# A change to a kernel

A Trainium2 kernel in raw Bass. Each change is traced through the code before it is run; then its result is given, and at the end why.

## The inputs

From the reference program:

~~~python
D_MODEL = 1024
BATCH = 1
SEQ = 256
DEPTH = 2
HEAD_DIM = 64
MIX_HALF = D_MODEL // 2
SGU_GROUPS = 4
SGU_WIDTH = MIX_HALF
SGU_GROUP_DIM = SGU_WIDTH // SGU_GROUPS
CHUNK = 128
DIFF_HEADS = MIX_HALF // (2 * HEAD_DIM)
DIFF_QK = DIFF_HEADS * 2 * HEAD_DIM
DIFF_V = DIFF_HEADS * 2 * HEAD_DIM
Q_BLOCK = 128
DIL_PAIRS = ((128, 1), (512, 4), (2048, 16))
DIL_GROUPS = len(DIL_PAIRS)
DIL_HEADS = MIX_HALF // HEAD_DIM
DIL_WIDTH = DIL_HEADS * HEAD_DIM
WIN_BLOCK = 128
CONV_WIDTH = MIX_HALF
CONV_K = 31
EVEN_IN = 2 * SGU_WIDTH + 2 * DIFF_QK + DIFF_V
ODD_IN = 2 * DIL_GROUPS * DIL_WIDTH + DIL_WIDTH + 2 * CONV_WIDTH
MIX_OUT = SGU_WIDTH + DIFF_V
N_EVEN = (DEPTH + 1) // 2
N_ODD = DEPTH // 2
N_EXPERTS = 16
N_EXPERT_GROUPS = 4
EXPERTS_PER_GROUP = N_EXPERTS // N_EXPERT_GROUPS
TOP_K = 2
EXPERT_FF = D_MODEL // 2
RMS_EPS = 1e-6
LN_EPS = 1e-5
kernel_name = 'hybrid_sgu_diffattn_dilated_conformer_moe'
~~~

The reference program's inputs, by name, type and shape:

~~~text
x: float32 [1, 256, 1024]
c: float32 [1, 1024]
norm1_g: float32 [2, 1024]
norm2_g: float32 [2, 1024]
ada_w: float32 [2, 1024, 6144]
ada_b: float32 [2, 6144]
ev_w_in: float32 [1, 1024, 2560]
ev_w_out: float32 [1, 1024, 1024]
sgu_ln_g: float32 [1, 512]
sgu_ln_b: float32 [1, 512]
sgu_w: float32 [1, 4, 128, 128]
sgu_b: float32 [1, 4, 128]
lam_q1: float32 [1, 64]
lam_k1: float32 [1, 64]
lam_q2: float32 [1, 64]
lam_k2: float32 [1, 64]
diff_subln_g: float32 [1, 128]
od_w_in: float32 [1, 1024, 4608]
od_w_out: float32 [1, 1024, 1024]
conv_w: float32 [1, 31, 512]
conv_b: float32 [1, 512]
conv_ln_g: float32 [1, 512]
conv_ln_b: float32 [1, 512]
router_w: float32 [1024, 16]
router_b: float32 [16]
moe_w_gu: float32 [2, 16, 1024, 1024]
moe_w_down: float32 [2, 16, 512, 1024]
final_g: float32 [1024]
~~~

## The kernel

This version passes the check below. Parts that the changes do not touch are left out, as marked.

~~~python
from contextlib import ExitStack
import concourse.bass as bass
from concourse import mybir
ALU = mybir.AluOpType
ACT = mybir.ActivationFunctionType
AX = mybir.AxisListType.X
F32 = mybir.dt.float32
F32R = mybir.dt.float32r
I32 = mybir.dt.int32
P = 128
D = 1024
KC = D // P
T = 2
PANELS = 7
POS = 16
BLOCKS = POS + 1
SLOTS = 64
W = 512
# ... lines 19 to 22 left out
C_C, C_NG, C_ADAB, C_CONVB, C_CLG, C_CLB = 0, 8, 40, 136, 140, 144
# ... lines 24 to 26 left out
C_ALL = C_RW + KC * 16
R_LNG, R_LNB, R_SUBG, R_LAM, R_RB = 0, 512, 1024, 1152, 1408
R_ALL = R_RB
EV_ORDER = [("v", 512), ("q", 1024), ("k", 1536), ("vd", 2048), ("u", 0)]
# ... lines 31 to 75 stand in the diff
       [("in", "gate"), ("ada", 4), ("in", "a"), ("ada", 5), ("in", "v"), ("ada", 6), ("ada", 7)]
       + [("in", n) for n, _ in OD_ORDER[3:7]] + [("ada", 8), ("in", "q2"), ("in", "k2"), ("ada", 9), ("ada", 10),
                                               ("ada", 11), ("out", 0), ("out", 1)]]
BODY = [body_items(True), body_items(False)]
PRE_AT = [0, len(PRE[0]) + len(BODY[0])]
# ... lines 81 to 83 left out
        self.slot = at % PANELS
        self.before = at // PANELS
        self.landed = 16 * (self.before + 1)
        self.done = self.before + 1
# ... lines 88 to 110 left out
def trunk(nc, x, cols, rows, router_b, ada_w, ev_w_in, ev_w_out, sgu_w, od_w_in, od_w_out, w_gu, w_down,
          final_g, out):
    ctx = ExitStack()
    with ctx:
        def sb(name, shape, dt=F32):
            return ctx.enter_context(nc.sbuf_tensor(name, shape, dt))
        def sem(name):
            return ctx.enter_context(nc.semaphore(name))
        ring = sb("ring", [P, PANELS, KC * W])
        xs = sb("xs", [P, T, D])
        xh = sb("xh", [P, T, D])
        hT = sb("hT", [P, KC, T * P])
        gb = sb("gb", [P, 2, D])
        col = sb("col", [P, C_ALL])
        ident = sb("ident", [P, P])
        ones = sb("ones", [P, P])
        tri = sb("tri", [P, P])
        dist = sb("dist", [P, 4, 2 * P])
# ... lines 129 to 136 stand in the diff
            return ring[:, s, :].rearrange("p (c n) -> p c n", c=KC)
        def view(off, *dims, base=scr):
# ... lines 139 to 144 stand in the diff
            if len(dims) == 3:
                v = v.rearrange("p (a b c) -> p a b c", a=dims[0], b=dims[1])
            return v
# ... lines 148 to 154 stand in the diff
        qscale = sm(96, 4)
        lamrow = sm(100, 8)
# ... lines 157 to 182 left out
        sel6 = sm(734, 6)
# ... lines 184 to 191 left out
        sc = [view(8192, 512), view(8704, 512)]
        pT = [view(9216, 512), view(9728, 512)]
        oo = view(10240, 512)
        row = view(10752, R_ALL)
        qz = [view(0, 4, 256), view(3072, 4, 256)]
# ... lines 197 to 226 stand in the diff
            "x_in", "cols_in", "rows_in", "rb_in", "fg_in", "sguw_in"))
        out_sem = sem("out_stored")
        const_step, consts, dist_i, dist_done, sguw_masked = (sem(n) for n in (
            "const_step", "consts", "dist_i", "dist_done", "sguw_masked"))
        cact_ready = sem("cact_ready")
        ada_step = sem("ada_step")
        dve_step = sem("dve_step")
        x_ready, ssq_ready, pow_done, xh_ready, xT_ready = (sem(n) for n in (
            "x_ready", "ssq_ready", "pow_done", "xh_ready", "xT_ready"))
        hT_dve, hT_act = sem("hT_dve"), sem("hT_act")
        turn_full, turn_free = sem("turn_full"), sem("turn_free")
        misc_full, misc_free = sem("misc_full"), sem("misc_free")
        fill_act = [sem("fill_act0"), sem("fill_act1")]
        fill_dve = [sem("fill_dve0"), sem("fill_dve1")]
        score_done, score_out, p_ready, a_ready, lam_part = (sem(n) for n in (
            "score_done", "score_out", "p_ready", "a_ready", "lam_part"))
        lam_exp = sem("lam_exp")
        vn_ready, sgu_mixed, aout_ready, bout_ready = (sem(n) for n in (
            "vn_ready", "sgu_mixed", "aout_ready", "bout_ready"))
        sq_ready, conv_ready, xc_ready, xn_ready, dout_ready, ediff_ready, e_ready, cout_ready = (sem(n) for n in (
            "sq_ready", "conv_ready", "xc_ready", "xn_ready", "dout_ready", "ediff_ready", "e_ready", "cout_ready"))
        conv_step = sem("conv_step")
        lgm_ready, pr_ready, oh_ready, flag_ready = (sem(n) for n in ("lgm_ready", "pr_ready", "oh_ready", "flag_ready"))
        p_built, sil_ready, act_ready, y_out, tail_full, tail_free = (sem(n) for n in (
            "p_built", "sil_ready", "act_ready", "y_out", "tail_full", "tail_free"))
        ov_in = [sem(f"over_in{l}") for l in range(2)]
        ov_pe = [sem(f"over_pe{l}") for l in range(2)]
# ... lines 254 to 259 stand in the diff
        pow_asked = sem("pow_asked")
        half_step = sem("half_step")
        qz_zero = sem("qz_zero")
        diag_ready = sem("diag_ready")
# ... lines 264 to 268 left out
        dn_v = [w_down[l].rearrange("e (c p) m -> e p c m", p=P) for l in range(2)]
        def rows4(s):
# ... lines 271 to 276 stand in the diff
                 [("in", n, h) for n, _ in OD_ORDER for h in range(2)] + [("out", j, t) for j in range(2) for t in range(2)]]
        DVE_EMPTIES = [{"k", "vd", 0, 1}, {"a", 0, 1}]
        def emptied(l, f):
            mine = FILLS[l][f][1] in DVE_EMPTIES[l]
            n = sum((FILLS[l][g][1] in DVE_EMPTIES[l]) == mine for g in range(f + 1))
            return (fill_dve if mine else fill_act)[l], n
        def wait_fill(eng, l, f):
            pl = pre_place(l, FILLS[l][f][:2])
            eng.wait_ge(panel_done[pl.slot], pl.done)
# ... lines 286 to 289 left out
        def _(sp):
            def load(pl, dst, src, wait):
                if wait:
                    sp.wait_ge(panel_done[pl.slot], pl.before)
                sp.dma_start(dst, src).then_inc(panel_in[pl.slot], 16)
            def load_pre(l):
                offs = dict(EV_ORDER if l == 0 else OD_ORDER)
                for k, (kind, n) in enumerate(PRE[l]):
                    pl = Place(PRE_AT[l] + k)
                    if kind == "ada":
                        src = ada_v[l][n // 4, n % 4]
                    elif kind == "in":
                        src = (ev_v if l == 0 else od_v)[:, :, offs[n]:offs[n] + W]
                    else:
                        src = out_v[l][:, :, n * W:(n + 1) * W]
                    load(pl, panel(pl.slot), src, PRE_AT[l] + k >= PANELS)
                    if l == 0 and k == 3:
                        sp.dma_start(sgw, sgu_w[0].rearrange("g t s -> t g s")).then_inc(sguw_in, 16)
                        sp.dma_start(rb_row[:, :], router_b.partition_broadcast(P)).then_inc(rb_in, 16)
            def load_body(l):
                e = 0
                for kind, k in BODY[l]:
                    pl = body_place(l, (kind, k))
# ... lines 313 to 315 left out
                    if kind == "X":
                        before = e
                        if k < 2:
                            e = k
                        else:
                            if k == 2:
# ... lines 322 to 328 stand in the diff
            def overflow(l):
                sp.wait_ge(flag_ready, l + 1)
                over = sp.value_load(flag[0:1, l:l + 1])
                with sp.If(over > 0):
                    end = BODY_AT[l] + len(BODY[l])
                    for at in range(end - PANELS, end):
                        sp.wait_ge(panel_done[at % PANELS], at // PANELS + 1)
                    with sp.Fori(0, POS) as e:
                        sp.wait_ge(ov_pe[l], e * 15 + 1)
                        sp.dma_start(rows4(0), gu_v[l][0, e]).then_inc(ov_in[l], 16)
                        sp.dma_start(rows4(1), gu_v[l][1, e]).then_inc(ov_in[l], 16)
                        sp.dma_start(rows4(2), dn_v[l][e]).then_inc(ov_in[l], 16)
                    sp.wait_ge(ov_pe[l], 15 * POS)
# ... lines 342 to 398 left out
        def _(pe):
# ... lines 400 to 448 left out
            def fill(l, f):
                p = f // 2
                kind, name, _ = FILLS[l][f]
                pl = pre_place(l, (kind, name))
# ... lines 453 to 459 left out
                x_part, w = (mixT if kind == "out" else hT), panel(pl.slot)
# ... lines 461 to 478 left out
            def attention(l, g, between):
                base = 6 * (g if l == 0 else g + 1)
# ... lines 481 to 531 left out
            def even():
                base = 0
# ... lines 534 to 611 left out
            def route(l):
# ... lines 613 to 622 left out
                pe.matmul(bank[7][:, 16:32], tri[:, :], oh1[:, 1, :], start=False, stop=True)
# ... lines 624 to 635 stand in the diff
                    for u in range(2):
                        for m in range(2):
                            ins = pe.matmul(b[64 * m:64 * m + 64, 256 * u:256 * u + 256], h[:, c, :],
                                            w[:, c, 512 * u + 256 * m:512 * u + 256 * m + 256],
                                            start=(first and c == 0 and u == 0), stop=(last and c == 3),
                                            skip_group_check=True)
                return ins
# ... lines 643 to 653 left out
            def slots_T(b, p, ks):
                for k in ks:
                    for t in range(T):
# ... lines 657 to 659 left out
            def scatter_part(p, k, y, t, m, first, last):
# ... lines 661 to 694 stand in the diff
                def turn_act(b):
                    pe.wait_ge(act_ready, nth(l, b))
                    act_T(fill_t("T", b), act_t[b % 2]).then_inc(t_full, 1)
                def result(b):
                    pl = body_place(l, ("D", position(b)))
# ... lines 700 to 706 stand in the diff
                        pe.wait_ge(t_free, t_at(l, "PT", b // 2))
                    for t in range(T):
                        for m in range(2):
# ... lines 710 to 733 stand in the diff
                        pe.wait_ge(panel_done[pl.slot], pl.done)
                        for m in range(4):
                            ins = pe.matmul(tb[:, m:m + 1], acc_experts[a % 2][:, m * P:(m + 1) * P], ones[:, 0:1],
                                            start=True, stop=True)
                        ins.then_inc(t_full, 1)
# ... lines 739 to 742 left out
            def overflow(l):
                pe.wait_ge(flag_ready, l + 1)
                over = pe.value_load(flag[0:1, l:l + 1])
                with pe.If(over > 0):
                    pe.wait_ge(tail_free, 4 * (l + 1))
                    with pe.Fori(0, POS) as e:
                        d = e * 21
# ... lines 750 to 758 stand in the diff
                            gate_up(bank[0], hg[0][:, 4:8, 0:SLOTS], rows4(1), False, True).then_inc(ov_pe[l], 1)
                            pe.wait_ge(ov_dve[l], d + (7 * q + 4))
                            act_T(bank[3], act_t[0]).then_inc(ov_pe[l], 1)
                            pe.wait_ge(ov_dve[l], d + (7 * q + 5))
                            down(bank[2], actT[0], rows4(2)).then_inc(ov_pe[l], 1)
                            pe.wait_ge(ov_dve[l], d + (7 * q + 6))
# ... lines 765 to 767 left out
                            ins.then_inc(ov_pe[l], 1)
                    pe.wait_ge(ov_dve[l], 21 * POS)
# ... lines 770 to 785 left out
        def _(act):
            turn = Turn()
            def turn_copy(dst, n):
                act.wait_ge(turn_full, turn.value(1))
                turn.tick()
                act.activation(dst, n, ACT.Copy).then_inc(turn_free, 1)
            def norm(ph):
# ... lines 793 to 802 left out
                for t in range(T):
                    act.activation(xh[:, t, :], xs[:, t, :], ACT.Copy, scale=rstd[:, t:t + 1]).then_inc(xh_ready, 1)
# ... lines 805 to 807 left out
                for c in range(4, 8):
# ... lines 809 to 814 stand in the diff
                t, hs, nh, nk = att_fill(l, j)
                act.wait_ge(score_out, n + 1)
                for v, h in enumerate(heads_of(hs)):
# ... lines 818 to 821 left out
            def attention(l, g, between):
                base = 6 * (g if l == 0 else g + 1)
# ... lines 824 to 840 left out
            def even():
# ... lines 842 to 844 left out
                for h in range(2):
                    wait_fill(act, 0, 2 + h)
                    for m in range(2):
                        c = 2 * h + m
                        for k in range(2):
                            r = slice(64 * k, 64 * k + 64)
                            ins = act.activation(qz[k][r, c, :], fill_bank(2 + h)[r, m * 256:(m + 1) * 256], ACT.Copy,
                                                 scale=0.125 * 4.0 ** (c + 1))
# ... lines 853 to 861 left out
            def empty_odd(f):
# ... lines 863 to 869 left out
                elif name[0] == "q":
                    for m in range(2):
                        c = 2 * h + m
                        ins = act.activation(qT[int(name[1]) % 2][:, c, :], b[:, m * 256:(m + 1) * 256], ACT.Copy,
                                             scale=qscale[:, c:c + 1])
# ... lines 875 to 878 left out
            def odd():
# ... lines 880 to 886 left out
                act.activation(sg, conv, ACT.Square).then_inc(sq_ready, 1)
                def conv_out():
                    act.wait_ge(xn_ready, 1)
                    for c in range(4):
                        act.activation(mixT[:, 4 + c, :], conv[:, c, :], ACT.Silu, scale=col[:, C_CLG + c:C_CLG + c + 1],
                                       bias=col[:, C_CLB + c:C_CLB + c + 1]).then_inc(dout_ready, 1)
# ... lines 893 to 897 left out
                for t in range(T):
                    mixed_T(t, 0, t)
            def route(l):
# ... lines 901 to 927 stand in the diff
                        act.wait_ge(panel_done[pl.slot], pl.done)
                    act.activation(sil[b % 2], bank[b % 2][:, 0:256], ACT.Silu).then_inc(sil_ready, 1)
                turn_out("T", BLOCKS - 1, actT[(BLOCKS - 1) % 2], 256)
            def overflow(l):
                act.wait_ge(flag_ready, l + 1)
                over = act.value_load(flag[0:1, l:l + 1])
                with act.If(over > 0):
                    with act.Fori(0, POS) as e:
                        for q in range(3):
                            act.wait_ge(ov_pe[l], e * 15 + (5 * q + 2))
                            act.activation(sil[0], bank[0][:, 0:256], ACT.Silu).then_inc(ov_act[l], 1)
                    act.wait_ge(ov_dve[l], 21 * POS)
            act.dma_start(xs[:, :, :], x.rearrange("(t p) d -> p t d", p=P)).then_inc(x_in, 16)
            act.dma_start(row, rows.partition_broadcast(P)).then_inc(rows_in, 16)
# ... lines 942 to 955 left out
            act.dma_start(out.rearrange("(t p) d -> p t d", p=P), xh[:, :, :]).then_inc(out_sem, 16)
            act.wait_ge(out_sem, 16)
        @block.vector
        def _(dve):
            misc = Turn()
            steps = [0]
            def step(ins):
                steps[0] += 1
                ins.then_inc(dve_step, 1)
                dve.wait_ge(dve_step, steps[0])
# ... lines 966 to 982 left out
            def ada_add(l, j, b):
                o = bass.ds(j * 4, 4)
                bias = col[:, C_ADAB:C_ADAB + 96].rearrange("p (l k) -> p l k", l=2)
# ... lines 986 to 992 left out
            def gates_out(s, halves=(0, 1)):
                for h in halves:
                    misc_in()
                    dve.tensor_copy(gb[:, s, h * W:(h + 1) * W], bank[7][:, :]).then_inc(misc_free, 1)
# ... lines 997 to 1013 left out
            def rstd_of(ph):
                dve.wait_ge(ssq_ready, 2 * (ph + 1))
                dve.tensor_scalar(rms_t, ssq, 1.0 / D, RMS_EPS, ALU.mult, ALU.add).then_inc(pow_asked, 1)
            def norm(ph):
# ... lines 1018 to 1023 left out
                for c in range(4):
                    dve.wait_ge(xT_ready, 4 * ph + c // 2 + 1)
# ... lines 1026 to 1031 stand in the diff
                if n >= 2 and (l == 0 or n >= 8):
                    dve.wait_ge(turn_full, at_turn_of(l, n - 2))
                o = s_[n % 2].rearrange("p (h k) -> p h k", h=nh)
                step(dve.tensor_tensor(o, bank[4 + n % 2][:, :].rearrange("p (h k) -> p h k", h=nh),
                                       dist[:, d:d + 1, 2 * P - nk:2 * P].to_broadcast([P, nh, nk]), ALU.subtract))
# ... lines 1037 to 1064 left out
            def sub_norm_scale(t):
# ... lines 1066 to 1068 left out
                step(dve.tensor_tensor(o4, o4, ms4[:, 4:8].unsqueeze(2).to_broadcast([P, 4, P]), ALU.mult))
                dve.scalar_tensor_tensor(out=b4, in0=o4, scalar=1.0 - LAM_INIT,
                                         in1=row[:, R_SUBG:R_SUBG + P].unsqueeze(1).to_broadcast([P, 4, P]),
                                         op0=ALU.mult, op1=ALU.mult).then_inc(bout_ready, 1)
# ... lines 1073 to 1079 stand in the diff
                xx = xs[:, t, j * W:(j + 1) * W]
                step(dve.tensor_tensor(xx, xx, tmp, ALU.add))
# ... lines 1082 to 1153 left out
            def odd():
# ... lines 1155 to 1169 left out
                def taps(js):
                    for j in js:
                        for c in range(4):
                            src = glu[:, c, j:j + 256]
# ... lines 1174 to 1238 left out
                cc = qT[0].rearrange("p a b -> p (a b)").rearrange("p (h n) -> p h n", h=16)
# ... lines 1240 to 1271 left out
            def route(l):
# ... lines 1273 to 1315 left out
                dve.tensor_copy(rg[:, 4, :], bank[7][:, 32:48]).then_inc(misc_free, 1)
                dve.wait_ge(misc_free, misc.n)
                slot_gates(pg[0], rg, 0)
                dve.tensor_copy(rg[:, 5, :], no16)
                counts = rg[:, 4, 2:16]
                low = no16[:, 2:16]
                step(dve.tensor_reduce(cmax[:, 0:1], counts, AX, ALU.max))
                step(dve.tensor_scalar(ohs[:, 2:16], counts, cmax[:, 0:1], 64.0, ALU.is_lt, ALU.mult))
# ... lines 1324 to 1364 stand in the diff
                xx = xs[:, t, h * W:(h + 1) * W]
                return dve.tensor_tensor(xx, bank[4 + k][:, :], xx, ALU.add)
            def experts(l):
                def activation(b):
                    dve.wait_ge(sil_ready, nth(l, b))
# ... lines 1370 to 1402 stand in the diff
                result(BLOCKS - 1)
# ... lines 1404 to 1406 left out
            def overflow(l):
                dve.wait_ge(flag_ready, l + 1)
                over = dve.value_load(flag[0:1, l:l + 1])
                with dve.If(over > 0):
                    dve.wait_ge(tail_free, 4 * (l + 1))
                    with dve.Fori(0, POS) as e:
                        p, a = e * 15, e * 3
                        for q in range(3):
# ... lines 1415 to 1418 left out
                            ins.then_inc(ov_dve[l], 1)
                            dve.wait_ge(ov_dve[l], e * 21 + (7 * q + 1))
                            for t in range(T):
                                dve.tensor_scalar(pcur[0][:, t, 0:SLOTS], slot_no[:, 0:SLOTS], rcur[:, t:t + 1], None,
                                                  ALU.is_equal)
                            for t in range(T):
                                ins = dve.tensor_scalar(pg[0][:, t, 0:P], slot_no, rcur[:, t:t + 1],
                                                        rg[:, 2 + t, bass.ds(e, 1)], ALU.is_equal, ALU.mult)
# ... lines 1427 to 1434 stand in the diff
                            dve.tensor_copy(actT[0].rearrange("p a b -> p (a b)"), bank[3][:, 0:256]).then_inc(ov_dve[l], 1)
                            dve.wait_ge(ov_pe[l], p + (5 * q + 4))
                            dve.tensor_tensor(ysb[0], bank[2][:, :], gb[:, 1, 0:W], ALU.mult).then_inc(ov_dve[l], 1)
                            dve.wait_ge(ov_pe[l], p + (5 * q + 5))
                            for k in range(4):
                                ins = add_x(k)
                            ins.then_inc(ov_dve[l], 1)
                    dve.wait_ge(ov_dve[l], 21 * POS)
# ... lines 1443 to 1481 left out
def kernel(x, c, norm1_g, norm2_g, ada_w, ada_b, ev_w_in, ev_w_out, sgu_ln_g, sgu_ln_b, sgu_w, sgu_b, lam_q1, lam_k1,
# ... lines 1483 to 1498 left out
    rows = np.concatenate([np.asarray(a).reshape(-1) for a in (
# ... lines 1500 to 1510 left out
~~~

## The check

Each version is built for the chip and then run in the instruction-level simulator with its race detector on. The run must end, and the outputs must be finite and agree with the reference within bounds. A version can fail by a data race, a semaphore race, a deadlock, NaN or inf, wrong values, a read of memory that it has not written, or a refusal by the build. The simulator fills memory that was never written with NaN and refuses most reads of bytes that still belong to an earlier tile.

## Change 1, to the kernel above

~~~diff
--- before.py
+++ after.py
@@ -31,45 +31,56 @@
 OD_ORDER = [("gate", 4096), ("a", 3584), ("v", 3072), ("q0", 0), ("k0", 1536), ("q1", 512), ("k1", 2048),
             ("q2", 1024), ("k2", 2560)]
 def position(b):
-    return min(b, POS - 1)
+    return b if b <= 2 else b - 1
 def body_items(ada):
     out = [("X", 0), ("Y", 0), ("X", 1), ("Y", 1), ("D", 0), ("D", 1)]
     if ada:
         out.append(("A", 0))
-    for k in range(2, POS):
-        out += [("X", k), ("Y", k)]
-        if k >= 3:
-            out.append(("D", k - 1))
+    out += [("X", 2), ("Y", 2), ("D", 2), ("X", 3), ("Y", 3)]
+    for k in range(4, POS):
+        out += [("X", k), ("Y", k), ("D", k - 1)]
         if ada and k % 4 == 1:
             out.append(("A", k // 4))
     return out + [("D", POS - 1)]
+GROUPS = [(0, 2), (2, 4), (4, 8), (8, 12), (12, 16), (16, 17)]
+FIRST_ROWS = [(0, 0, 2), (0, 1, 3)]
+ROWS_AT = {0: [(1, 0, 2)], 1: [(1, 1, 2)], 2: [(2, 0, 2), (2, 1, 3)], 3: [(2, 2, 2), (2, 3, 3)], 12: [(5, 0, 2)]}
+ROWS_AT.update({4 + n: [(3, n, 2)] for n in range(4)})
+ROWS_AT.update({8 + n: [(4, n, 2)] for n in range(4)})
+SLOTS_AT = {1: 2, 2: 3, 5: 4, 9: 5}
+def group_of(b):
+    return next(g for g, (a, z) in enumerate(GROUPS) if a <= b < z)
+def width(g):
+    return SLOTS * (GROUPS[g][1] - GROUPS[g][0])
+def chunks(g, n):
+    per = 512 // width(g)
+    return range(n * per, (n + 1) * per)
 def y_uses():
-    out = [("H0", 0)]
+    out = [("H", g, n) for g, n, k in FIRST_ROWS if k == 2]
     for b in range(BLOCKS):
-        j = b // 2 + 1
-        if 2 * j < BLOCKS:
-            out.append((f"H{b % 2}", j))
+        out += [("H", g, n) for g, n, k in ROWS_AT.get(b, []) if k == 2]
         if b:
             out.append(("D", b - 1))
     return out + [("D", BLOCKS - 1)]
 def t_uses(l):
-    out = [("H1", 0)]
+    out = [("H", g, n) for g, n, k in FIRST_ROWS if k == 3]
     for b in range(BLOCKS):
         if b:
             out.append(("T", b - 1))
+        out += [("H", g, n) for g, n, k in ROWS_AT.get(b, []) if k == 3]
         if b % 2 == 1 or b == BLOCKS - 1:
             out.append(("PT", b // 2))
-        if l == 0 and b % 4 == 2:
+        if l == 0 and b % 4 == 3:
             out.append(("A", b // 4))
     return out + [("T", BLOCKS - 1)]
 Y_USES, T_USES = y_uses(), [t_uses(0), t_uses(1)]
-def y_at(l, kind, n):
-    return l * len(Y_USES) + Y_USES.index((kind, n)) + 1
-def h_at(l, kind, n):
-    rows = [u for u in Y_USES if u[0] != "D"]
-    return l * len(rows) + rows.index((kind, n)) + 1
-def t_at(l, kind, n):
-    return l * len(T_USES[0]) + T_USES[l].index((kind, n)) + 1
+def y_at(l, *use):
+    return l * len(Y_USES) + Y_USES.index(use) + 1
+def h_at(l, *use):
+    rows = [u for u in Y_USES if u[0] == "H"]
+    return l * len(rows) + rows.index(use) + 1
+def t_at(l, *use):
+    return l * len(T_USES[0]) + T_USES[l].index(use) + 1
 PRE = [[("ada", 0), ("ada", 1), ("ada", 2), ("ada", 3), ("in", "v"), ("in", "q"), ("ada", 4), ("ada", 5), ("in", "k"),
         ("in", "vd"), ("ada", 6), ("ada", 7), ("in", "u"), ("ada", 8), ("ada", 9), ("out", 0), ("out", 1),
         ("ada", 10), ("ada", 11)],
@@ -129,8 +140,14 @@
         slot_no = dist[:, 0, 0:P]
         small = sb("small", [P, 896])
         flag = sb("flag", [P, 2], I32)
-        SCR = 12416
-        scr = sb("scr", [P, SCR])
+        HEAD, TAIL = 7168, 5632
+        scr = sb("scr", [P, HEAD])
+        mod = sb("mod", [P, 2, 48])
+        table = sb("table", [P, 344])
+        order = sb("order", [P, 16], I32)
+        rb_row = sb("rb_row", [P, 16])
+        with nc.sbuf_tensor("tail", [P, TAIL], F32) as tail:
+            pass
         bank = [ctx.enter_context(nc.psum_tensor(f"bank{b}", [P, 512], F32)) for b in range(8)]
         mixT = xh[:, :, :].rearrange("p t (a n) -> p (t a) n", n=2 * P)
         def panel(s):
@@ -139,6 +156,8 @@
             n = 1
             for d in dims:
                 n *= d
+            if base is scr and off >= HEAD:
+                base, off = tail, off - HEAD
             v = base[:, off:off + n]
             if len(dims) == 2:
                 v = v.rearrange("p (a b) -> p a b", a=dims[0])
@@ -148,7 +167,6 @@
         sm = lambda off, *dims: view(off, *dims, base=small)
         cact = sm(0, 8)
         ssq, rms_t, rstd = sm(8, 2), sm(10, 2), sm(12, 2)
-        mod = sb("mod", [P, 2, 48])
         shift = lambda l, s, c: mod[:, l, 24 * s + c:24 * s + c + 1]
         scale = lambda l, s, c: mod[:, l, 24 * s + 8 + c:24 * s + 9 + c]
         nslope = sm(80, 2, 8)
@@ -197,30 +215,30 @@
         wT, sgw = view(1024, 4, 128), view(3072, 4, 128)
         acc_even = [gb[:, 1, 0:W], gb[:, 1, W:2 * W]]
         acc_odd = [gb[:, 0, 0:W], gb[:, 0, W:2 * W]]
-        acc_experts = [view(7168, 512), view(7680, 512)]
+        acc_experts = acc_odd
         sg = gb[:, 1, :].rearrange("p (c n) -> p c n", c=4)
         glu = view(5120, 4, 286)
-        conv = view(6272, 4, 256)
-        sc_o = [view(7296, 512), view(7808, 512)]
-        pT_o = [view(8320, 512), view(8832, 512)]
-        og = view(9344, 3, 16, 64)
-        pcur = [view(256 * k, 2, P) for k in range(2)]
-        pg = [view(512 + 512 * k, 2, 2 * P) for k in range(2)]
-        pt = [view(1536 + 512 * k, 2, 2 * P) for k in range(2)]
-        hg = [view(2560 + 1024 * k, 8, P) for k in range(2)]
-        sil = [view(4608 + 256 * k, 256) for k in range(2)]
-        act_t = [view(5120 + 256 * k, 256) for k in range(2)]
-        actT = [view(5632 + 256 * k, 2, P) for k in range(2)]
-        ysb = [view(6144 + 512 * k, 512) for k in range(2)]
-        table = sb("table", [P, 344])
+        conv = view(7168, 4, 256)
+        sc_o = [view(6272, 512), view(8192, 512)]
+        pT_o = [view(8704, 512), view(9216, 512)]
+        og = view(9728, 3, 16, 64)
+        hT_all = hT[:, :, :].rearrange("p c n -> p (c n)")
+        x_hi, x_lo = sb("x_hi", [P, T, D], F32R), sb("x_lo", [P, T, D], F32R)
+        slots = sb("slots", [P, 2, T, 4 * SLOTS], F32R)
+        pcur = [slots[:, k] for k in range(2)]
+        pg = [view(512 * k, 2, 2 * P) for k in range(2)]
+        pt = [view(1024 + 512 * k, 2, 2 * P) for k in range(2)]
+        hg = [view(2048 + 2048 * k, 8, 4 * SLOTS) for k in range(2)]
+        actT = [view(6144 + 256 * k, 2, P) for k in range(2)]
+        ysb = [hT_all[:, 512 * k:512 * k + 512] for k in range(2)]
+        sil = [hT_all[:, 1024 + 256 * k:1280 + 256 * k] for k in range(2)]
+        act_t = [hT_all[:, 1536 + 256 * k:1792 + 256 * k] for k in range(2)]
         rg = view(0, 6, 16, base=table)
         rgs = view(96, 6, 17, base=table)
         r6 = view(198, 6, 14, base=table)
         ohs = view(282, 16, base=table)
         rover = view(298, 2, 16, base=table)
-        order = sb("order", [P, 16], I32)
-        rb_row = sb("rb_row", [P, 16])
-        fgrow = hT[:, 0:4, :].rearrange("p c n -> p (c n)")
+        fgrow = gb[:, 0, :]
         panel_in = [sem(f"panel_in{s}") for s in range(PANELS)]
         panel_done = [sem(f"panel_done{s}") for s in range(PANELS)]
         x_in, cols_in, rows_in, rb_in, fg_in, sguw_in = (sem(n) for n in (
@@ -254,6 +272,7 @@
         ov_dve = [sem(f"over_dve{l}") for l in range(2)]
         ov_act = [sem(f"over_act{l}") for l in range(2)]
         final_ready = sem("final_ready")
+        hi_ready, lo_ready = sem("hi_ready"), sem("lo_ready")
         pg_built, order_ready, slots_ready, first_done = (sem(n) for n in (
             "pg_built", "order_ready", "slots_ready", "first_done"))
         h_full, y_free, t_full, t_free = (sem(n) for n in ("h_full", "y_free", "t_full", "t_free"))
@@ -271,6 +290,8 @@
             return ring[:, s, :].rearrange("p (c m) -> p c m", c=4)
         def built(l, j):
             return (POS // 2 + 1) * l + j + 1
+        def mapped(l, g):
+            return len(GROUPS) * l + g + 1
         def nth(l, b):
             return BLOCKS * l + b + 1
         FILLS = [[("in", n, h) for n, _ in EV_ORDER for h in range(2)] + [("out", j, t) for j in range(2) for t in range(2)],
@@ -322,7 +343,7 @@
                                 sp.wait_ge(order_ready, l + 1)
                             e = sp.value_load(order[0:1, k:k + 1], min_val=0, max_val=POS - 1)
                     if kind == "D":
-                        src = dn_v[l][k if k < 2 else e if k == POS - 1 else before]
+                        src = dn_v[l][k if k < 2 else e if k in (2, POS - 1) else before]
                     else:
                         src = gu_v[l][0 if kind == "X" else 1, e]
                     load(pl, rows4(pl.slot), src, True)
@@ -624,12 +645,13 @@
                 pe.matmul(bank[7][:, 32:48], ones[:, :], oh1[:, 0, :], start=True, stop=False)
                 ins = pe.matmul(bank[7][:, 32:48], ones[:, :], oh1[:, 1, :], start=False, stop=True)
                 give(misc, ins)
-            def gather(b, half, slots, width):
-                for c in range(4):
-                    cc = 4 * half + c
+            def gather(b, ccs, slots, w):
+                for c, cc in enumerate(ccs):
                     for t in range(T):
-                        ins = pe.matmul(b[:, c * width:(c + 1) * width], xh[:, t, cc * P:(cc + 1) * P],
-                                        slots[:, t, 0:width], start=(t == 0), stop=(t == T - 1))
+                        for x_part in (x_hi, x_lo):
+                            ins = pe.matmul(b[:, c * w:(c + 1) * w], x_part[:, t, cc * P:(cc + 1) * P],
+                                            slots[:, t, 0:w], start=(t == 0 and x_part is x_hi),
+                                            stop=(t == T - 1 and x_part is x_lo))
                 return ins
             def gate_up(b, h, w, first, last):
                 for c in range(4):
@@ -661,34 +683,35 @@
                 r = slice(64 * m, 64 * m + 64)
                 return pe.matmul(bank[4 + 2 * t + m][:, :], p[r, k, t * P:(t + 1) * P], y[r, :], start=first, stop=last)
             def experts(l):
-                def fill_y(kind, n):
-                    if y_at(l, kind, n) > 1:
-                        pe.wait_ge(y_free, y_at(l, kind, n) - 1)
+                def fill_y(*use):
+                    if y_at(l, *use) > 1:
+                        pe.wait_ge(y_free, y_at(l, *use) - 1)
                     return bank[2]
-                def fill_t(kind, n):
-                    if t_at(l, kind, n) > 1:
-                        pe.wait_ge(t_free, t_at(l, kind, n) - 1)
+                def fill_t(*use):
+                    if t_at(l, *use) > 1:
+                        pe.wait_ge(t_free, t_at(l, *use) - 1)
                     return bank[3]
-                def half_rows(j, half):
-                    if half == 0:
-                        pe.wait_ge(p_built, built(l, j))
-                    b = fill_t("H1", 0) if (j, half) == (0, 1) else fill_y(f"H{half}", j)
-                    ins = gather(b, half, pcur[j % 2], P)
-                    ins.then_inc(t_full if (j, half) == (0, 1) else h_full, 1)
+                def rows(g, n, k):
+                    if n == 0:
+                        pe.wait_ge(p_built, mapped(l, g))
+                    b = (fill_y if k == 2 else fill_t)("H", g, n)
+                    gather(b, chunks(g, n), pcur[g % 2], width(g)).then_inc(h_full if k == 2 else t_full, 1)
+                def rows_there(g, half):
+                    for gg, n, k in sum(ROWS_AT.values(), FIRST_ROWS):
+                        if gg == g and chunks(g, n)[0] // 4 == half:
+                            pe.wait_ge(*((y_free, y_at(l, "H", g, n)) if k == 2 else (t_free, t_at(l, "H", g, n))))
                 def up(b, half):
-                    j, k = b // 2, position(b)
+                    g, k = group_of(b), position(b)
                     pl = body_place(l, ("XY"[half], k))
                     pe.wait_ge(panel_in[pl.slot], pl.landed)
                     if half == 0 and b >= 2:
                         pe.wait_ge(act_ready, nth(l, b - 2))
-                    if b % 2 == 0:
-                        if j == 0 and half == 1:
-                            pe.wait_ge(t_free, t_at(l, "H1", 0))
-                        else:
-                            pe.wait_ge(y_free, y_at(l, f"H{half}", j))
-                    ins = gate_up(bank[b % 2], hg[j % 2][:, 4 * half:4 * half + 4, 64 * (b % 2):64 * (b % 2) + 64],
+                    if b == GROUPS[g][0]:
+                        rows_there(g, half)
+                    o = SLOTS * (b - GROUPS[g][0])
+                    ins = gate_up(bank[b % 2], hg[g % 2][:, 4 * half:4 * half + 4, o:o + SLOTS],
                                   rows4(pl.slot), half == 0, half == 1)
-                    if b != POS - 1:
+                    if b != 2:
                         ins.then_inc(panel_done[pl.slot], 1)
                     elif half == 1:
                         ins.then_inc(first_done, 1)
@@ -700,7 +723,7 @@
                     pe.wait_ge(t_free, t_at(l, "T", b))
                     pe.wait_ge(panel_in[pl.slot], pl.landed)
                     down(fill_y("D", b), actT[b % 2], rows4(pl.slot)).then_inc(*(
-                        (first_done, 1) if b == POS - 1 else (panel_done[pl.slot], 1)))
+                        (first_done, 1) if b == 2 else (panel_done[pl.slot], 1)))
                 def scatter(b):
                     pe.wait_ge(y_free, y_at(l, "D", b))
                     if b % 2 == 0:
@@ -710,24 +733,24 @@
                             ins = scatter_part(pt[b // 2 % 2], b % 2, ysb[b % 2], t, m, b == 0, b == BLOCKS - 1)
                             if b == BLOCKS - 1:
                                 ins.then_inc(tail_full, 1)
-                half_rows(0, 0)
-                half_rows(0, 1)
+                pe.wait_ge(lo_ready, 2 * (l + 1))
+                for g, n, k in FIRST_ROWS:
+                    rows(g, n, k)
                 for b in range(BLOCKS):
-                    j = b // 2 + 1
                     up(b, 0)
                     if b >= 1:
                         turn_act(b - 1)
                     if b >= 2:
                         scatter(b - 2)
-                    if 2 * j < BLOCKS:
-                        half_rows(j, b % 2)
+                    for g, n, k in ROWS_AT.get(b, []):
+                        rows(g, n, k)
                     if b % 2 == 1 or b == BLOCKS - 1:
                         pe.wait_ge(pg_built, built(l, b // 2))
                         slots_T(fill_t("PT", b // 2), pg[b // 2 % 2], range(2 if b % 2 else 1)).then_inc(t_full, 1)
                     up(b, 1)
                     if b >= 1:
                         result(b - 1)
-                    if l == 0 and b % 4 == 2:
+                    if l == 0 and b % 4 == 3:
                         a = b // 4
                         pl = body_place(0, ("A", a))
                         tb = fill_t("A", a)
@@ -750,9 +773,7 @@
                         for q in range(3):
                             pe.wait_ge(ov_dve[l], d + (7 * q + 2))
                             slots_T(bank[3], pg[0], range(1))
-                            gather(bank[2], 0, pcur[0], SLOTS)
-                            ins = gather(bank[2][:, 4 * SLOTS:8 * SLOTS], 1, pcur[0], SLOTS)
-                            ins.then_inc(ov_pe[l], 1)
+                            gather(bank[2], range(KC), pcur[0], SLOTS).then_inc(ov_pe[l], 1)
                             pe.wait_ge(ov_dve[l], d + (7 * q + 3))
                             pe.wait_ge(ov_in[l], e * 48 + 48)
                             gate_up(bank[0], hg[0][:, 0:4, 0:SLOTS], rows4(0), True, False)
@@ -809,6 +830,9 @@
                     act.wait_ge(xT_ready, 4 * ph + c // 2 + 1)
                     act.activation(hT[:, c, :], bank[c // 2][:, 256 * (c % 2):256 * (c % 2) + 256], ACT.Identity,
                                    scale=scale(l, s, c), bias=shift(l, s, c)).then_inc(hT_act, 1)
+                if s == 1:
+                    for t in range(T):
+                        act.activation(x_hi[:, t, :], xh[:, t, :], ACT.Copy).then_inc(hi_ready, 1)
             def mixed_T(k, c0, t):
                 turn_copy(mixT[:, c0:c0 + 4, t * P:(t + 1) * P], bank[6][:, :].rearrange("p (c n) -> p c n", c=4))
             def exps(l, n, j, s_, nm, den):
@@ -901,27 +925,28 @@
                 act.wait_ge(lgm_ready, l + 1)
                 act.activation(pr, lg, ACT.Exp).then_inc(pr_ready, 1)
             def experts(l):
-                def rows_in_place(j):
-                    act.wait_ge(h_full, h_at(l, "H0", j))
-                    for c in range(4):
-                        ins = act.activation(hg[j % 2][:, c, :], bank[2][:, c * P:(c + 1) * P], ACT.Identity,
-                                             scale=scale(l, 1, c), bias=shift(l, 1, c))
+                def rows_in_place(g, n):
+                    act.wait_ge(h_full, h_at(l, "H", g, n))
+                    w = width(g)
+                    for c, cc in enumerate(chunks(g, n)):
+                        ins = act.activation(hg[g % 2][:, cc, 0:w], bank[2][:, c * w:(c + 1) * w], ACT.Identity,
+                                             scale=scale(l, 1, cc), bias=shift(l, 1, cc))
                     ins.then_inc(y_free, 1)
                 def turn_out(kind, n, dst, w):
                     act.wait_ge(t_full, t_at(l, kind, n))
                     act.activation(dst.rearrange("p a b -> p (a b)")[:, 0:w], bank[3][:, 0:w], ACT.Copy).then_inc(t_free, 1)
-                rows_in_place(0)
+                rows_in_place(0, 0)
                 for b in range(BLOCKS):
-                    j = b // 2 + 1
                     if b >= 1:
                         turn_out("T", b - 1, actT[(b - 1) % 2], 256)
-                    if b % 2 == 0 and 2 * j < BLOCKS:
-                        rows_in_place(j)
+                    for g, n, k in ROWS_AT.get(b, []):
+                        if n % 2 == 0:
+                            rows_in_place(g, n)
                     if b % 2 == 1 or b == BLOCKS - 1:
                         turn_out("PT", b // 2, pt[b // 2 % 2], 512 if b % 2 else 256)
                     if b >= 2:
                         act.wait_ge(act_ready, nth(l, b - 2))
-                    if b == POS - 1:
+                    if b == 2:
                         act.wait_ge(first_done, 2 * l + 1)
                     else:
                         pl = body_place(l, ("Y", position(b)))
@@ -1026,6 +1051,11 @@
                     dve.tensor_scalar(hT[:, c, :], bank[c // 2][:, 256 * (c % 2):256 * (c % 2) + 256],
                                       scale(l, s, c), shift(l, s, c),
                                       ALU.mult, ALU.add).then_inc(hT_dve, 1)
+                if s == 1:
+                    for t in range(T):
+                        dve.wait_ge(hi_ready, 2 * l + t + 1)
+                        dve.tensor_tensor(x_lo[:, t, :], xh[:, t, :], x_hi[:, t, :].bitcast(F32), ALU.subtract)\
+                           .then_inc(lo_ready, 1)
             def scores(l, n, j, s_, nm, d):
                 t, hs, nh, nk = att_fill(l, j)
                 dve.wait_ge(score_done, n + 1)
@@ -1073,7 +1103,7 @@
             def residual(l, f, k):
                 j, t = k // 2, k % 2
                 wait_fill(dve, l, f + k)
-                tmp = scr[:, 8192 + 512 * (k % 2):8704 + 512 * (k % 2)]
+                tmp = view(8192 + 512 * (k % 2), 512)
                 sem_, n = emptied(l, f + k)
                 dve.tensor_tensor(tmp, fill_bank(f + k)[:, :], gb[:, 0, j * W:(j + 1) * W], ALU.mult).then_inc(sem_, 1)
                 dve.wait_ge(sem_, n)
@@ -1324,41 +1354,39 @@
                 step(dve.tensor_tensor(ohs[:, 2:16], ohs[:, 2:16], low, ALU.add))
                 step(dve.tensor_reduce(cmax[:, 1:2], ohs[:, 2:16], AX, ALU.min))
                 step(dve.tensor_scalar(ohs, no16, cmax[:, 1:2], None, ALU.is_equal))
-                most = ohs[:, 2:16].unsqueeze(1).to_broadcast([P, 6, 14])
-                step(dve.tensor_tensor(r6, rg[:, :, 2:16], most, ALU.mult))
+                step(dve.tensor_tensor(r6, rg[:, :, 2:16], ohs[:, 2:16].unsqueeze(1).to_broadcast([P, 6, 14]), ALU.mult))
                 step(dve.tensor_reduce(sel6, r6, AX, ALU.add))
-                step(dve.tensor_tensor(r6, rg[:, :, 2:16], r6, ALU.subtract))
-                step(dve.tensor_tensor(rgs[:, :, 2:16], rg[:, :, 15:16].to_broadcast([P, 6, 14]), most, ALU.mult))
-                step(dve.tensor_tensor(rgs[:, :, 2:16], rgs[:, :, 2:16], r6, ALU.add))
-                step(dve.tensor_copy(rgs[:, :, 15], sel6))
-                dve.tensor_copy(order[:, 2:16], rgs[:, 5, 2:16]).then_inc(order_ready, 1)
-                dve.tensor_copy(rgs[:, 2:4, 16], sel6[:, 2:4])
-                step(dve.tensor_scalar(rgs[:, 0:2, 16], sel6[:, 0:2], -float(SLOTS), None, ALU.add))
+                dve.tensor_copy(rgs[:, :, 2], sel6)
+                dve.tensor_copy(rgs[:, 2:4, 3], sel6[:, 2:4])
+                step(dve.tensor_scalar(rgs[:, 0:2, 3], sel6[:, 0:2], -float(SLOTS), None, ALU.add))
                 slot_map(pcur[1], rgs, 1)
+                others = ohs[:, 3:16].unsqueeze(1).to_broadcast([P, 6, 13])
+                step(dve.tensor_tensor(r6[:, :, 1:14], rg[:, :, 3:16], r6[:, :, 1:14], ALU.subtract))
+                step(dve.tensor_tensor(rgs[:, :, 4:17], rg[:, :, 2:3].to_broadcast([P, 6, 13]), others, ALU.mult))
+                step(dve.tensor_tensor(rgs[:, :, 4:17], rgs[:, :, 4:17], r6[:, :, 1:14], ALU.add))
+                dve.tensor_copy(order[:, 2:3], rgs[:, 5, 2:3])
+                dve.tensor_copy(order[:, 3:16], rgs[:, 5, 4:17]).then_inc(order_ready, 1)
                 step(dve.tensor_scalar(ohs, ohs, -float(SLOTS), -float(SLOTS), ALU.mult, ALU.add))
                 step(dve.tensor_tensor(rover, rg[:, 0:2, :], ohs.unsqueeze(1).to_broadcast([P, 2, 16]), ALU.add))
                 step(dve.tensor_tensor(ohs, ohs, rg[:, 4, :], ALU.add))
                 step(dve.tensor_reduce(cmax[:, 0:1], ohs, AX, ALU.max))
                 dve.tensor_scalar(flag[:, l:l + 1], cmax[:, 0:1], 0.0, None, ALU.is_gt).then_inc(flag_ready, 1)
-            def columns(j):
-                return [c for c in (2 * j, 2 * j + 1) if c < BLOCKS]
-            def slot_map(dst, table, j):
-                for k, c in enumerate(columns(j)):
+            def slot_map(dst, table, g):
+                for k, c in enumerate(range(*GROUPS[g])):
                     for t in range(T):
                         ins = dve.tensor_scalar(dst[:, t, k * SLOTS:(k + 1) * SLOTS], slot_no[:, 0:SLOTS],
                                                 table[:, t, c:c + 1], None, ALU.is_equal)
                 ins.then_inc(p_built, 1)
             def slot_gates(dst, table, j):
-                for k, c in enumerate(columns(j)):
+                for k, c in enumerate(range(2 * j, min(2 * j + 2, BLOCKS))):
                     for t in range(T):
                         ins = dve.tensor_scalar(dst[:, t, k * P:(k + 1) * P], slot_no, table[:, t, c:c + 1],
                                                 table[:, 2 + t, c:c + 1], ALU.is_equal, ALU.mult)
                 ins.then_inc(pg_built, 1)
-            def gather_cols(h, l, half, src, width):
-                for c in range(4):
-                    cc = 4 * half + c
-                    ins = dve.tensor_scalar(h[:, cc, 0:width], src[:, c * width:(c + 1) * width], scale(l, 1, cc),
-                                            shift(l, 1, cc), ALU.mult, ALU.add)
+            def rows_in_place(h, l, ccs, src, w):
+                for c, cc in enumerate(ccs):
+                    ins = dve.tensor_scalar(h[:, cc, 0:w], src[:, c * w:(c + 1) * w], scale(l, 1, cc), shift(l, 1, cc),
+                                            ALU.mult, ALU.add)
                 return ins
             def add_x(k):
                 t, h = k // 2, k % 2
@@ -1370,33 +1398,34 @@
                     dve.tensor_tensor(act_t[b % 2], bank[b % 2][:, 256:512], sil[b % 2], ALU.mult).then_inc(act_ready, 1)
                 def result(b):
                     pl = body_place(l, ("D", position(b)))
-                    dve.wait_ge(*((first_done, 2 * l + 2) if b == POS - 1 else (panel_done[pl.slot], pl.done)))
+                    dve.wait_ge(*((first_done, 2 * l + 2) if b == 2 else (panel_done[pl.slot], pl.done)))
                     dve.tensor_tensor(ysb[b % 2], bank[2][:, :], gb[:, 1, 0:W], ALU.mult).then_inc(y_free, 1)
                 def ada_part(a, blocks):
                     ada_acc(acc_experts, a, body_place(0, ("A", a)), blocks)
                 def ada_end(a):
                     dve.wait_ge(t_full, t_at(0, "A", a))
                     ada_add(1, a, bank[3]).then_inc(t_free, 1)
-                dve.wait_ge(t_full, t_at(l, "H1", 0))
-                gather_cols(hg[0], l, 1, bank[3], P).then_inc(t_free, 1)
+                def rows(g, n, k):
+                    dve.wait_ge(*((h_full, h_at(l, "H", g, n)) if k == 2 else (t_full, t_at(l, "H", g, n))))
+                    rows_in_place(hg[g % 2], l, chunks(g, n), bank[k], width(g)).then_inc(y_free if k == 2 else t_free, 1)
+                rows(0, 1, 3)
                 for b in range(BLOCKS):
-                    j = b // 2 + 1
                     if b >= 1:
                         activation(b - 1)
                     if b >= 2:
                         result(b - 2)
+                    for g, n, k in ROWS_AT.get(b, []):
+                        if n % 2 == 1:
+                            rows(g, n, k)
                     if b % 2 == 0 and b:
                         slot_gates(pg[b // 2 % 2], rgs, b // 2)
-                    if l == 0 and b % 4 == 2:
+                    if b in SLOTS_AT:
+                        slot_map(pcur[SLOTS_AT[b] % 2], rgs, SLOTS_AT[b])
+                    if l == 0 and b % 4 == 3:
                         ada_part(b // 4, range(4, KC))
-                    if l == 0 and b % 4 == 3:
-                        ada_end(b // 4)
-                    if b % 2 == 1 and 2 * j < BLOCKS:
-                        dve.wait_ge(h_full, h_at(l, "H1", j))
-                        gather_cols(hg[j % 2], l, 1, bank[2], P).then_inc(y_free, 1)
-                        if 2 * j + 2 < BLOCKS:
-                            slot_map(pcur[(j + 1) % 2], rgs, j + 1)
-                    if l == 0 and b % 4 == 1:
+                    if l == 0 and b and b % 4 == 0:
+                        ada_end(b // 4 - 1)
+                    if l == 0 and b % 4 == 2 and b < BLOCKS - 1:
                         ada_part(b // 4, range(4))
                 activation(BLOCKS - 1)
                 result(BLOCKS - 2)
@@ -1427,8 +1456,7 @@
                             ins.then_inc(ov_dve[l], 1)
                             dve.wait_ge(ov_pe[l], p + (5 * q + 1))
                             dve.tensor_copy(pt[0][:, 0, :], bank[3][:, 0:256])
-                            gather_cols(hg[0], l, 0, bank[2], SLOTS)
-                            gather_cols(hg[0], l, 1, bank[2][:, 4 * SLOTS:8 * SLOTS], SLOTS).then_inc(ov_dve[l], 1)
+                            rows_in_place(hg[0], l, range(KC), bank[2], SLOTS).then_inc(ov_dve[l], 1)
                             dve.wait_ge(ov_act[l], a + (q + 1))
                             dve.tensor_tensor(act_t[0], bank[0][:, 256:512], sil[0], ALU.mult).then_inc(ov_dve[l], 1)
                             dve.wait_ge(ov_pe[l], p + (5 * q + 3))
~~~

### Trace

1. The diff, hunk by hunk.
- `position`, `body_items`, `GROUPS`, `ROWS_AT`, `SLOTS_AT`, `y_uses`, `t_uses`: the repeated expert moves from the last block to blocks 2 and 3, and rows are gathered in groups of 1, 2 or 4 blocks.
- `scr` shrinks to 7168 words. `tail` (5632 words) is opened and closed, and `x_hi`, `x_lo`, `slots` follow it. `mod`, `table`, `order`, `rb_row` move ahead of it.
- `view` redirects offsets from 7168 up to `tail`. `conv`, `sc_o`, `pT_o`, `og`, `pg`, `pt`, `hg`, `actT` move. `ysb`, `sil`, `act_t` go into `hT`. `acc_experts` and `fgrow` go into `gb[:, 0]`.
- New semaphores `hi_ready`, `lo_ready`. `mapped` replaces `built` for `p_built`.
- SP: the source of D. PE: `gather`, `rows`, `rows_there`, `first_done` at b=2. ACT: the `x_hi` copy and `rows_in_place`. DVE: `x_lo`, route columns, the new expert order, overflow.

2. Space. The old `scr` was 12416 words; the new pair peaks at 7168+5632 = 12800, which is 1536 bytes more. Printed tensors: ring 28672, xs/xh/hT/gb 8192, ident/ones/tri 384, dist 1024, small 896, flag 2, mod/table/order/rb_row 472, and 12800, giving 52442 words = 209768 bytes without `col`. The Trainium skill's SBUF page gives about 208 KiB usable. That leaves about 3,000 bytes, or about 760 words, for `col`. Its last printed offset is 144, plus 4, unseen constants and 128 for the router. `C_RW` is left out; 31 taps times 4 chunks would bring it near 400. The total cannot be closed exactly, but no printed line exceeds it.

3. Does the closed `tail` overlap the right tensors? `x_hi` is 2048 words, `x_lo` 2048, `slots` 2*2*256 = 1024: 5120 in all, under 5632. Nothing that must live across phases is shown allocated after `tail`. `row` sits at tail 3584..4992, over `x_lo` and `slots`, but its printed reader is `sub_norm_scale` in the even mixer, before experts. `og` ends at 9728+3072 = 12800, exactly the end. `conv` starts at 7168 and `glu` ends at 6264, so no printed view straddles 7168. Lines 184 to 191 are left out.

4. Who orders the new writes into `tail`? ACT writes `x_hi` after its `xT_ready` waits. Those follow `xh`, computed from `xs` after the DVE residual whose `tmp` lies at 8192..9216. DVE writes `x_lo` after `hi_ready >= 2*l+t+1`: values 1, 2, then 3, 4, matching two increments per layer. PE waits `lo_ready >= 2*(l+1)` before any gather. ACT reads its own `xh` only after PE, gated by `xh_ready`, transposed it. Closed.

5. Are the operands legal? The stationary `x_part` and moving `slots` are both F32R, output is F32 in PSUM, and every output region is at most 512 columns: 4*128, 2*256 or 8*64. Each region finishes its four-matmul accumulation before the next `start`, so clearing a bank's bits costs no open sum. The map holds 0 and 1 and `x_lo` carries the rounding remainder, so precision is kept.

6. Panels. Order is X0 Y0 X1 Y1 D0 D1 A0 X2 Y2 D2 X3 Y3 X4 Y4 D3 X5 Y5 D4 A1. With seven slots, X2 waits for X0, D2 for X1, Y3 for D0 (PE b=1), Y4 for A0 (DVE b=3), D3 for X2 (released at b=3), Y5 for D2 (released by `result(3)` at b=4). PE needs Y4 and D3 at b=5 and Y5 at b=6. A3 takes D10's slot, released at b=12, and is needed at b=14. No cycle.

7. SP sources. At D2, `e` is X2's expert; X3 and X4 then make `before` expert 3 at D3; D14 uses `before` and D15 uses `e`. `order[2]` is column 2, `order[3:16]` is columns 4..16 (13 each), matching `position(b) = b-1`.

8. Double use of the busiest expert. At b=2 PE leaves `panel_done` alone: up half 1 gives `first_done` 2l+1 and `result(2)` gives 2l+2; b=3 releases X2, Y2, D2. ACT at b=2 waits 2l+1 and DVE `result(2)` waits 2l+2. Consistent.

9. Route values. `sel6` fills column 2, and column 3 has its slot indices less 64. For columns 4..16, rows 3..15 have the busiest zeroed and expert 2 put there. If expert 2 is busiest, `others` is zero and nothing changes. The two unstepped copies precede a `step` before `slot_map` reads. Closed.

10. Bank 2 and 3 order. PE per b: T(b-1), H in bank 3, PT, then A; `t_uses` has that order. Bank 2: rows, then D(b-1), as `y_uses`. At b=3 PE fills T2, H(2,3), PT1, A0; ACT drains T2 and PT1, DVE drains H(2,3) and A0 (`ada_end` at b=4). Each fill waits for the preceding release. DVE at b=3 ends `ada_part` without needing later PE work, so `panel_done` for A0 arrives. The last, A3, is filled at b=15 and drained at b=16.

11. Could `hg` be overwritten while read? Group 2 writes `hg[0]` at b=2,3, and ACT saw Y1 done at the end of b=1; DVE saw `sil_ready` for block 1. Group 3 writes `hg[1]` at 4..7, after blocks 2 and 3. Group 4 writes at 8..11, after 4..7. Group 5 writes at 12, after 8..11. `rows_there` covers n=0,1 for half 0 and n=2,3 for half 1 at width 256. Closed.

12. `pcur`. Group 2 is mapped at DVE b=1, after `rows(0, 1, 3)` saw both group 0 gathers. Group 3 at b=2 follows `rows(1, 1, 2)`. Group 4 at b=5 follows `rows(2, 3, 3)`. Group 5 at b=9 follows (3,3) at b=7. `p_built` totals six per layer with `mapped`; the group 0 call lies in left-out route lines.

13. `hT` as buffers: `ysb` 0..1024, `sil` 1024..1536, `act_t` 1536..2048. The router's `hT` reads precede the expert matmuls on PE, and the Trainium skill's TensorE page says matmuls complete in program order, so `panel_done` of Y0 covers them before `sil` is written. The next norm writes `hT` only after the last results reach `xs`.

14. `gb[:, 0]`: the layer 0 residual reads it on DVE before `ada_acc` writes. PE's last read is waited for by `ada_end(3)`. `fgrow`'s load is left out; the old load could only follow the layer 1 router's reading of `hT`, by which time that residual is done.

15. Overflow: `gather(bank[2], range(KC), pcur[0], SLOTS)` fills 512 columns, the same eight blocks as before, and DVE reads them after `ov_pe`. `x_lo` still stands.

16. Weighing. No printed line yields a race, cycle or wrong index. The riskiest new access is the write and read of `x_hi` and `x_lo` over the closed `tail`, closed by `pe.wait_ge(lo_ready, 2 * (l + 1))` and the residual-to-norm chain. Remaining doubt is the space total and unseen views across 7168. The forecast is a pass.

Verdict before the run: it passes the check (chance of passing: 77 in 100).

### Result

The version passed the check. It also gave the right result on a Trainium2 chip.

## Why change 1 passed

A near version failed with a data race:

~~~text
RaceCondition: Single-core race (core 0)
WRITE(table) without proper synchronization with prior op WRITE(table) which is DVE instruction #293, but this WRITE is only synchronized with DVE instructions through #291.
Prior Instruction I-6642 : DVE TensorCopy out=[dt.float32@table_set+99:[[344, 128], [17, 6]]] in=[dt.float32@small_set+734:[[896, 128], [1, 6]]] 
[cut]
~~~

From that version to this one:

~~~diff
--- before.py
+++ after.py
@@ -1357,6 +1357,6 @@
                 step(dve.tensor_tensor(r6, rg[:, :, 2:16], ohs[:, 2:16].unsqueeze(1).to_broadcast([P, 6, 14]), ALU.mult))
                 step(dve.tensor_reduce(sel6, r6, AX, ALU.add))
-                for k, c in enumerate((2, 3)):
-                    dve.tensor_copy(rgs[:, :, c], sel6)
+                dve.tensor_copy(rgs[:, :, 2], sel6)
+                dve.tensor_copy(rgs[:, 2:4, 3], sel6[:, 2:4])
                 step(dve.tensor_scalar(rgs[:, 0:2, 3], sel6[:, 0:2], -float(SLOTS), None, ALU.add))
                 slot_map(pcur[1], rgs, 1)
~~~

The riskiest place is column 3 of `rgs` in `route` on DVE. Three writes to columns 2 and 3 run with no wait between them:

- `dve.tensor_copy(rgs[:, :, 2], sel6)` writes column 2, all six rows.
- `dve.tensor_copy(rgs[:, 2:4, 3], sel6[:, 2:4])` writes column 3, rows 2 and 3.
- `step(dve.tensor_scalar(rgs[:, 0:2, 3], ...))` writes column 3, rows 0 and 1. It waits only after itself.

Their bytes are disjoint, so no order among them is needed. The wait of that last `step` then stands before `slot_map(pcur[1], rgs, 1)` reads columns 2 and 3. Rows 4 and 5 of column 3 stay unfilled, and no printed line reads them: `order` takes row 5 at columns 2 and 4 to 16, and the gates read rows 2 and 3.

The near version looped `dve.tensor_copy(rgs[:, :, c], sel6)` over 2 and 3. The message prints the output as table+99, six rows at stride 17. `rgs` starts at 96, so that is the whole of column 3, instruction #293. The next write, to rows 0 and 1 of that column, is synchronized only through #291, likely the stepped reduce into `sel6`. The message does not print the second instruction; the following `tensor_scalar` is likely it.

The deciding rule comes from the message: two writes of the same bytes need an order, even both on DVE.

The trace in hindsight. The forecast was right. No one step decided it. Step 9 reached the place but tested only the later reads: "precede a `step` before `slot_map` reads". It never asked whether the copy into column 3 and the `tensor_scalar` overlap, so the main risk was closed by half. Step 9 is also false in "rows 3..15 have the busiest zeroed": `rg` has six rows, and `rg[:, :, 3:16]` is columns 3 to 15. Step 6 walked only the layer 0 panel order, which holds `A` items; layer 1 has none. The result settles step 2's open space total and the unseen views that steps 3 and 16 left open. The size of `col` was a guess; steps 12, 13 and 14 leaned partly on left-out lines.

To carry over. When consecutive DVE writes fill parts of one small table without a wait between them, intersect their row and column ranges with each other, as well as checking the wait before the later reader.
